# Two-layer network: gated delta net, differential attention, squared-ReLU MLPs, layer norms

A Trainium2 kernel in Tile, and a series of changes to it. Each change is traced through the code, then its result is given.

`kernel_body` queues weight multiplications through `gemm` into `self.plan`, and `run` walks them in steps of a few 128-row slices of a weight matrix. `load_weights` brings each slice in by DMA and splits it into a high and a low F32R part; `product` issues three TensorE matmuls per slice and 512-column group into the PSUM tile `acc[g, t]`, and a callback `evac` reads the sum when the last slice is done. Activations are split the same way and stored transposed, in `xhl` or in `[P, D]` block tiles, so that they serve as the stationary operand. Attention and the delta-rule solve run as small units that `pump` interleaves between matmuls, as `run` does with what `pending` holds; the layer norms run in the `evac` of `residual`. Tile derives the semaphores from the reads and writes of each tile, and `issue_after` adds ordering edges on an engine.

## The inputs

The reference program's inputs, by name, type and shape:

~~~text
x: float32 [1, 256, 2048]
gdn_w_in: float32 [1, 2048, 8224]
gdn_conv_w: float32 [1, 4, 6144]
gdn_a_log: float32 [1, 16]
gdn_dt_bias: float32 [1, 16]
gdn_norm_w: float32 [1, 128]
gdn_w_out: float32 [1, 2048, 2048]
diff_w_q: float32 [1, 2048, 2048]
diff_lambda: float32 [1, 4, 64]
diff_subln_w: float32 [1, 128]
diff_w_o: float32 [1, 2048, 2048]
shared_w_kv: float32 [2048, 4096]
mlp_w_up: float32 [2, 2048, 8192]
mlp_w_down: float32 [2, 8192, 2048]
ln_g: float32 [2, 2, 2048]
ln_b: float32 [2, 2, 2048]
~~~

## The kernel

This version passes the check below.

~~~python
import math
from collections import deque
from contextlib import ExitStack, nullcontext
import concourse.bass as bass
import concourse.tile as tile
from concourse import mybir
from concourse.masks import make_identity
from concourse._compat import with_exitstack
F32 = mybir.dt.float32
F32R = mybir.dt.float32r
I32 = mybir.dt.int32
AF = mybir.ActivationFunctionType
ALU = mybir.AluOpType
AX = mybir.AxisListType
PSUM = bass.MemoryType.PSUM
P = 128
T = 256
NT = T // P
D = 2048
KD = D // P
DFF = 8192
C = 1024
G = 512
NG = C // G
SC = 4
ALPHA = 4.0**0.25
LN_EPS = 1e-5
GDN_EPS = 1e-6
SUBLN_EPS = 1e-5
RSQRT_GUESS = 1593440824.0
class Trunk:
    def __init__(self, ctx, tc):
        self.tc, self.nc = tc, tc.nc
        pool = lambda name, bufs, **kw: ctx.enter_context(tc.tile_pool(name=name, bufs=bufs, **kw))
        nc = self.nc
        self.const = pool("const", 1)
        self.raw = pool("raw", 4)
        self.hi = pool("hi", 6)
        self.lo = pool("lo", 6)
        self.blk_pool = pool("blk", 11)
        self.sm_pool = pool("sm", 8)
        self.tiny = pool("tiny", 3)
        self.dram = pool("dram", 2, space=bass.MemoryType.DRAM)
        self.acc = pool("acc", 4, space=PSUM)
        self.ps_pool = pool("ps", 4, space=PSUM)
        self.plan, self.units, self.chain, self.pending, self.last = [], deque(), deque(), deque(), None
        self.ident = self.const.tile([P, P], F32, name="ident")
        make_identity(nc, self.ident)
        self.xhl = self.const.tile([P, 2, NT, KD, P], F32R, name="xhl")
        self.mask = self.const.tile([P, T], F32, name="mask")
        self.head_w = self.const.tile([P, P], F32, name="head_w")
    def blk(self, dt=F32):
        return self.blk_pool.tile([P, D], dt, name="blk")
    def sm(self, dt=F32):
        return self.sm_pool.tile([P, G], dt, name="sm")
    def ps(self):
        return self.ps_pool.tile([P, G], F32, name="ps")
    def small(self, shape, name, dt=F32):
        return self.tiny.tile([P] + shape, dt, name=name)
    def split(self, hi, lo, src, engine=None):
        self.nc.scalar.copy(hi, src)
        (engine or self.nc.vector).tensor_tensor(lo, src, hi.bitcast(F32), op=ALU.subtract)
    def rsqrt(self, dst, x, shape):
        v = self.nc.vector
        y, t = self.small(shape, "rsq_y"), self.small(shape, "rsq_t")
        v.tensor_scalar(y.bitcast(I32), x.bitcast(I32), -0.5, float(0x5F3759DF), op0=ALU.mult, op1=ALU.add)
        for i in range(3):
            v.tensor_tensor(t, y, y, op=ALU.mult)
            v.scalar_tensor_tensor(t, t, -0.5, x, op0=ALU.mult, op1=ALU.mult)
            v.scalar_tensor_tensor(dst if i == 2 else y, t, 1.5, y, op0=ALU.add, op1=ALU.mult)
    def rsqrt_column(self, dst, x):
        v = self.nc.vector
        y, t = self.small([1], "rsq_y1"), self.small([1], "rsq_t1")
        a = -(8192.0 ** (-1.0 / 27.0))
        guess = RSQRT_GUESS - 2.0**31
        v.tensor_scalar(y.bitcast(I32), x.bitcast(I32), -0.5, guess, op0=ALU.mult, op1=ALU.add)
        for i, c in enumerate((3 * a**2, 12 * a**6, 768 * a**18)):
            v.scalar_tensor_tensor(t, y, x, y, op0=ALU.mult, op1=ALU.mult)
            last = v.scalar_tensor_tensor(dst if i == 2 else y, t, c, y, op0=ALU.subtract, op1=ALU.mult)
        return last
    def after(self, ins):
        return self.tc.issue_after(ins.ins) if ins is not None else nullcontext()
    def x_stat(self, k, part, t):
        return self.xhl[:, part, t, k]
    @staticmethod
    def act_stat(act):
        return lambda k, part, t: Trunk.act_view(act[k // 4])[:, part, t, k % 4]
    def gemm(self, nk, wsrc, stat, evac, pre=None, rate=1, need=None, cuts=None):
        self.plan.append((nk, wsrc, stat, evac, pre, rate, need, cuts or [SC] * (nk // SC)))
    def run(self):
        steps = [(i, sum(gm[7][:n]), c) for i, gm in enumerate(self.plan) for n, c in enumerate(gm[7])]
        loaded, self.hold = {}, None
        self.load_weights(loaded, *steps[0])
        acc = {}
        for j, (i, s, n) in enumerate(steps):
            nk, _, stat, evac, pre, rate, need, _ = self.plan[i]
            if s == 0:
                acc = {}
                if pre is not None:
                    pre()
            if need is not None:
                need(s)
            ws = loaded.pop((i, s))
            for t in range(NT):
                turns = [(g,) for g in range(NG)] if s + n >= nk and t == NT - 1 else [range(NG)]
                for gs in turns:
                    for n_, (k, wh, wl) in enumerate(ws):
                        self.product(acc, k, nk, t, gs, wh, wl, stat)
                        if n_ and self.pending:
                            fn, args = self.pending.popleft()
                            with self.after(self.last):
                                fn(*args)
                    if s + n >= nk:
                        for g in gs:
                            evac(g, t, acc[g, t])
                if t == 0 and j + 1 < len(steps):
                    with self.after(self.hold):
                        self.load_weights(loaded, *steps[j + 1], self.hold is not None)
                    self.hold = None
                self.pump(rate)
    def load_weights(self, loaded, i, s, n, share=False):
        wsrc = self.plan[i][1]
        ws = []
        for k in range(s, s + n):
            wr = self.raw.tile([P, C], F32, name="wr")
            self.nc.sync.dma_start(wr, wsrc(k))
            wh = self.hi.tile([P, C], F32R, name="wh")
            wl = self.lo.tile([P, C], F32R, name="wl")
            self.split(wh, wl, wr, self.nc.gpsimd if share and k % 2 else None)
            ws.append((k, wh, wl))
        loaded[i, s] = ws
    def product(self, acc, k, nk, t, gs, wh, wl, stat):
        xh, xl = stat(k, 0, t), stat(k, 1, t)
        for g in gs:
            if k == 0:
                acc[g, t] = self.acc.tile([P, G], F32, name="acc")
            ps = acc[g, t]
            c = slice(g * G, (g + 1) * G)
            mm = self.nc.tensor.matmul
            mm(ps, xh, wh[:, c], start=(k == 0), stop=False)
            mm(ps, xh, wl[:, c], start=False, stop=False)
            self.last = mm(ps, xl, wh[:, c], start=False, stop=(k == nk - 1))
    def later(self, fn, *args):
        self.units.append((fn, args))
    def soon(self, fn, *args):
        self.pending.append((fn, args))
    def pump(self, n):
        if self.chain:
            fn, args = self.chain.popleft()
            fn(*args)
        while n > 0 and self.units:
            fn, args = self.units.popleft()
            fn(*args)
            n -= 1
    def drain(self):
        while self.units or self.chain:
            self.pump(1)
    def transpose4(self, src):
        pt = self.ps().rearrange("p (i q) -> p i q", i=4)
        for i in range(4):
            self.nc.tensor.transpose(pt[:, i], src[:, i * P : (i + 1) * P], self.ident)
        return pt
    def to_features(self, src, dst, t):
        self.split(dst[:, 0, t], dst[:, 1, t], self.transpose4(src))
    @staticmethod
    def act_view(a):
        return a.rearrange("p (s t k q) -> p s t k q", s=2, t=NT, k=4)
    @staticmethod
    def cols(w, c0, r0=0):
        return lambda k: w[r0 + k * P : r0 + (k + 1) * P, c0 : c0 + C]
    def load_rows(self, x):
        r = [self.blk() for _ in range(NT)]
        for t in range(NT):
            for c in (slice(0, C), slice(C, D)):
                self.nc.scalar.dma_start(r[t][:, c], x[t * P : (t + 1) * P, c])
        return r
    def load_x(self, x):
        r = [self.blk() for _ in range(NT)]
        cut = lambda q: slice(q * G, (q + 1) * G)
        def turn(t, q):
            with self.after(self.last):
                self.to_features(r[t][:, cut(q)], self.xhl[:, :, :, q * 4 : q * 4 + 4], t)
        for c in (cut(0), slice(G, D)):
            for t in range(NT):
                self.nc.scalar.dma_start(r[t][:, c], x[t * P : (t + 1) * P, c])
        for q in range(D // G):
            for t in range(NT):
                if q == 0:
                    turn(t, q)
                else:
                    self.later(turn, t, q)
    def ln_load(self, ln):
        nc = self.nc
        ln["g"], ln["b"] = self.blk(), self.blk()
        nc.gpsimd.dma_start(ln["g"], ln["g_src"].partition_broadcast(P))
        nc.gpsimd.dma_start(ln["b"], ln["b_src"].partition_broadcast(P))
        ln["st"] = [self.small([4, 6], "ln_st") for _ in range(NT)]
    def ln_stats(self, ln, t):
        v = self.nc.vector
        mv, rs = self.small([2], "ln_mv"), self.small([1], "ln_rs")
        v.bn_aggr(mv, ln["st"][t].rearrange("p q s -> p (q s)"))
        v.tensor_scalar(rs, mv[:, 1:2], LN_EPS, None, op0=ALU.add)
        rr = self.small([1], "ln_rr")
        ln["end"] = self.rsqrt_column(rr, rs)
        ln["mv", t], ln["rs", t] = mv, rr
    def ln_apply(self, ln, t, q):
        v = self.nc.vector
        c = slice(q * G, (q + 1) * G)
        xc = self.r[t][:, c]
        v.scalar_tensor_tensor(xc, xc, ln["mv", t][:, 0:1], ln["g"][:, c], op0=ALU.subtract, op1=ALU.mult)
        v.scalar_tensor_tensor(xc, xc, ln["rs", t], ln["b"][:, c], op0=ALU.mult, op1=ALU.add)
        if ln["out"] is None:
            self.to_features(xc, self.xhl[:, :, :, q * 4 : q * 4 + 4], t)
        else:
            self.nc.sync.dma_start(ln["out"][t * P : (t + 1) * P, c], xc)
    def ln_finish(self, ln, t, own):
        nc = self.nc
        shift = self.small([1], "ln_sh")
        nc.vector.scalar_tensor_tensor(shift, ln["mv", t][:, 0:1], -1.0, ln["rs", t], op0=ALU.mult, op1=ALU.mult)
        for q in range(own, D // G):
            c = slice(q * G, (q + 1) * G)
            xc = self.r[t][:, c]
            nc.scalar.activation(xc, xc, AF.Identity, bias=shift, scale=ln["rs", t])
            nc.gpsimd.tensor_tensor(xc, xc, ln["g"][:, c], op=ALU.mult)
            nc.gpsimd.tensor_tensor(xc, xc, ln["b"][:, c], op=ALU.add)
            nc.scalar.dma_start(ln["out"][t * P : (t + 1) * P, c], xc)
        for q in range(own):
            self.ln_apply(ln, t, q)
    def residual(self, n, alpha, ln=None):
        def ev(gi, t, ps):
            q = n * NG + gi
            rc = self.r[t][:, q * G : (q + 1) * G]
            self.nc.vector.scalar_tensor_tensor(rc, rc, alpha, ps, op0=ALU.mult, op1=ALU.add)
            if ln is not None:
                self.nc.vector.bn_stats(ln["st"][t][:, q], rc)
                if q == D // G - 1:
                    self.ln_stats(ln, t)
                    with self.after(ln["end"]):
                        if ln["out"] is not None:
                            self.ln_finish(ln, t, 2 + t)
                        elif t == 0:
                            self.ln_apply(ln, 0, 0)
                            self.ln_apply(ln, 0, 1)
                        else:
                            self.ln_apply(ln, 1, 0)
                            self.ln_apply(ln, 1, 1)
                            for n_ in range(2, D // G):
                                self.ln_apply(ln, 0, n_)
                                self.ln_apply(ln, 1, n_)
                    self.hold = ln["end"]
        return ev
    @staticmethod
    def ends(n):
        return [5, 5, 6] if n == D // C - 1 else None
    def project_out(self, w, act, g, b, pre=None, need=None, out=None):
        ln = dict(g_src=g, b_src=b, out=out)
        def before():
            if pre is not None:
                pre()
            self.ln_load(ln)
        for n in range(D // C):
            self.gemm(
                KD, self.cols(w, n * C), self.act_stat(act), self.residual(n, ALPHA, ln),
                pre=before if n == 0 else None, need=need if n == 0 else None, cuts=self.ends(n),
            )
    def mlp(self, w_up, w_down, g, b, out=None):
        NQ = 4
        FQ = DFF // NQ
        ln = dict(g_src=g, b_src=b, out=out)
        for f in range(NQ):
            h = []
            def up(n, h=h):
                def ev(gi, t, ps):
                    if t == 0:
                        h.append(self.blk(F32R))
                    a = self.sm()
                    self.nc.scalar.activation(a, ps, AF.Relu)
                    self.nc.vector.tensor_tensor(a, a, a, op=ALU.mult)
                    self.soon(self.to_features, a, self.act_view(h[n * NG + gi]), t)
                return ev
            last = f == NQ - 1
            for n in range(FQ // C):
                self.gemm(
                    KD, self.cols(w_up, f * FQ + n * C), self.x_stat, up(n), cuts=[6, 5, 5] if f == n == 0 else None
                )
            for n in range(D // C):
                self.gemm(
                    FQ // P, self.cols(w_down, n * C, f * FQ), self.act_stat(h),
                    self.residual(n, ALPHA if f == 0 else 1.0, ln if last else None),
                    pre=(lambda: self.ln_load(ln)) if last and n == 0 else None,
                    cuts=self.ends(n) if last else None,
                )
    def gated_deltanet(self, x, w_in, conv_w, a_log, dt_bias, norm_w, w_out, g, b, out=None):
        nc = self.nc
        v_ = nc.vector
        NH, DK, HH = 16, 128, 8
        one = self.const
        mask = self.mask
        after = one.tile([P, P], F32R, name="g_after")
        ones = one.tile([P, P], F32R, name="g_ones")
        col1 = one.tile([P, 1], F32, name="g_col1")
        cw = one.tile([P, 4 * 48 + 80], F32, name="g_cw")[:, : 4 * 48]
        nw = self.head_w
        beta = one.tile([P, NT, NH], F32, name="g_beta")
        gl = one.tile([P, 2, NT, NH], F32R, name="g_g")
        st = dict(act=[])
        def constants():
            nc.gpsimd.memset(mask, 1.0)
            nc.gpsimd.affine_select(
                out=mask[:, :P], in_=mask[:, :P], compare_op=ALU.is_ge, fill=0.0, base=0,
                pattern=[[1, P]], channel_multiplier=-1,
            )
            v_.tensor_scalar(after, mask[:, :P], -1.0, 1.0, op0=ALU.mult, op1=ALU.add)
            v_.tensor_copy(ones, mask[:, P:])
            nc.gpsimd.memset(col1, 1.0)
            nc.gpsimd.dma_start(nw, norm_w.partition_broadcast(P))
            v_.tensor_scalar(nw, nw, 0.5, None, op0=ALU.mult)
            taps = conv_w.rearrange("j (c p) -> (j c) p", p=P)
            ct = self.sm()
            nc.gpsimd.dma_start(ct[:, :P], taps[:P])
            nc.gpsimd.dma_start(ct[:64, P : 2 * P], taps[P:])
            self.later(tap_columns, ct)
        def tap_columns(ct):
            pt = self.ps()
            nc.tensor.transpose(pt[:, :P], ct[:, :P], self.ident)
            nc.tensor.transpose(pt[:, P : P + 64], ct[:64, P : 2 * P], self.ident[:64, :64])
            v_.tensor_copy(cw, pt[:, :192])
        def gates():
            wr, wh, wl = self.sm(), self.blk(F32R), self.blk(F32R)
            w4 = lambda a: a.rearrange("p (k c n) -> p k c n", k=KD, c=4)
            nc.gpsimd.dma_start(
                wr.rearrange("p (k n) -> p k n", n=2 * NH),
                w_in[:, 4 * D : 4 * D + 2 * NH].rearrange("(k p) n -> p k n", p=P),
            )
            self.split(w4(wh), w4(wl), wr.rearrange("p (k c n) -> p k c n", k=KD, c=1).broadcast_to([P, KD, 4, 2 * NH]))
            pg = self.ps()
            pv4 = pg.rearrange("p (s t q) -> p s t q", s=2, t=NT)
            for k in range(KD):
                xk = self.xhl[:, :, :, k]
                c = slice(k * P, (k + 1) * P)
                nc.tensor.matmul(pv4, wh[:, c], xk, start=(k == 0), stop=False, skip_group_check=True)
                nc.tensor.matmul(pv4[:, 0], wl[:, c], xk[:, 0], start=False, stop=(k == KD - 1), skip_group_check=True)
            gt = self.sm()
            nc.scalar.copy(gt[:, T:], pg[:, T:])
            v_.tensor_tensor(gt[:, :T], pg[:, :T], gt[:, T:], op=ALU.add)
            ps = self.ps()
            for t in range(NT):
                nc.tensor.transpose(
                    ps[:, t * 2 * NH : (t + 1) * 2 * NH], gt[: 2 * NH, t * P : (t + 1) * P], self.ident[: 2 * NH, : 2 * NH]
                )
            pv = ps[:, : NT * 2 * NH].rearrange("p (t c n) -> p t c n", t=NT, c=2)
            nc.scalar.activation(beta, pv[:, :, 0], AF.Tanh, scale=0.5)
            v_.tensor_scalar(beta, beta, 0.5, 0.5, op0=ALU.mult, op1=ALU.add)
            w = self.sm()[:, : 6 * NT * NH].rearrange("p (w t n) -> p w t n", w=6, t=NT)
            al = w[:, 5]
            nc.gpsimd.dma_start(al[:, 0], a_log.partition_broadcast(P))
            nc.gpsimd.dma_start(al[:, 1], dt_bias.partition_broadcast(P))
            xa, e, s, s2, p = (w[:, i] for i in range(5))
            v_.tensor_tensor(xa, pv[:, :, 1], al[:, 1:2].broadcast_to([P, NT, NH]), op=ALU.add)
            v_.tensor_scalar(s, xa, -1.0, None, op0=ALU.mult)
            v_.tensor_tensor(s, s, xa, op=ALU.min)
            nc.scalar.activation(e, s, AF.Exp)
            nc.scalar.activation(al[:, 0], al[:, 0], AF.Exp)
            v_.tensor_scalar(s, e, 2.0, None, op0=ALU.add)
            v_.reciprocal(s, s)
            v_.tensor_tensor(s, s, e, op=ALU.mult)
            v_.tensor_tensor(s2, s, s, op=ALU.mult)
            v_.tensor_scalar(p, s2, 2.0 / 17, 2.0 / 15, op0=ALU.mult, op1=ALU.add)
            for n in (13, 11, 9, 7, 5, 3, 1):
                v_.tensor_tensor(p, p, s2, op=ALU.mult)
                v_.tensor_scalar(p, p, 2.0 / n, None, op0=ALU.add)
            v_.tensor_tensor(p, p, s, op=ALU.mult)
            v_.scalar_tensor_tensor(p, xa, 0.0, p, op0=ALU.max, op1=ALU.add)
            v_.scalar_tensor_tensor(p, p, -1.0, al[:, 0:1].broadcast_to([P, NT, NH]), op0=ALU.mult, op1=ALU.mult)
            v_.tensor_copy(gl[:, 0], p)
            v_.tensor_tensor(gl[:, 1], p, gl[:, 0].bitcast(F32), op=ALU.subtract)
        def conv(raw, h, ct, dst):
            y = self.sm().rearrange("p (i t) -> p i t", i=2)
            for i in range(2):
                u, w = raw[:, h + i], lambda j: cw[:, j * 48 + ct + i : j * 48 + ct + i + 1]
                v_.tensor_scalar(y[:, i], u, w(3), None, op0=ALU.mult)
                for j in (2, 1, 0):
                    d = 3 - j
                    v_.scalar_tensor_tensor(y[:, i, d:], u[:, : T - d], w(j), y[:, i, d:], op0=ALU.mult, op1=ALU.add)
            th = raw[:, h : h + 2]
            nc.scalar.activation(th, y, AF.Tanh, scale=0.5)
            v_.scalar_tensor_tensor(dst, th, 1.0, y, op0=ALU.add, op1=ALU.mult)
        def qk_unit(raw, h, ct, dst, S):
            conv(raw, h, ct + h, dst[:, h : h + 2])
            sq = self.sm()
            nc.scalar.activation(sq.rearrange("p (i t) -> p i t", i=2), dst[:, h : h + 2], AF.Square)
            pn = self.ps()
            for i in range(2):
                for t in range(NT):
                    c = t * 2 + i
                    o = i * T + t * P
                    nc.tensor.matmul(pn[:, c : c + 1], sq[:, o : o + P], col1, start=True, stop=True)
            v_.tensor_scalar(
                S[:, :, h : h + 2], pn[:, :4].rearrange("p (t i) -> p t i", t=NT), 4 * GDN_EPS, None, op0=ALU.add
            )
        def v_unit(raw, h, ct, rv, rsc):
            vT = self.sm()
            conv(raw, h, ct + h, vT.rearrange("p (i t) -> p i t", i=2))
            pt = self.transpose4(vT)
            for i in range(2):
                for t in range(NT):
                    nc.scalar.activation(rv[:, t, h + i], pt[:, i * 2 + t], AF.Copy, scale=rsc[:, t, h + i : h + i + 1])
        def channels(a, gi, t, raw):
            nc.scalar.copy(raw[:, gi * 4 : gi * 4 + 4, t * P : (t + 1) * P], self.transpose4(a))
        def scalars(hf, H):
            rk = self.small([NT, HH], "g_rk")
            self.rsqrt(rk, hf["Sk"], [NT, HH])
            hf["c"] = self.small([NT, HH], "g_c")
            hf["rsc"] = self.small([NT, HH], "g_rsc")
            hf["so"] = self.small([NT, HH], "g_so")
            v_.tensor_tensor(hf["c"], rk, rk, op=ALU.mult)
            v_.tensor_tensor(hf["c"], hf["c"], beta[:, :, H : H + HH], op=ALU.mult)
            v_.scalar_tensor_tensor(hf["rsc"], hf["Sk"], 0.25, rk, op0=ALU.mult, op1=ALU.mult)
            self.rsqrt(hf["so"], hf["Sq"], [NT, HH])
            v_.tensor_scalar(hf["so"], hf["so"], 2 * DK**-0.5, None, op0=ALU.mult)
        def score(hf, H, h):
            if h == 0:
                hf["U1"] = self.blk().rearrange("p (h t) -> p h t", h=HH)
                hf["A1"] = self.blk().rearrange("p (h t) -> p h t", h=HH)
                hf["UA2"] = self.blk().rearrange("p (c h t) -> p c h t", c=2, h=HH)
            E1 = [self.sm(F32R).rearrange("p (i t) -> p i t", i=2) for _ in range(2)]
            E2 = self.sm(F32R).rearrange("p (s i t) -> p s i t", s=2, i=2)
            for s in range(2):
                for i in range(2):
                    n = H + h + i
                    gs = gl[:, s].bitcast(F32)
                    v_.tensor_scalar(E1[s][:, i], mask, gs[:, 0, n : n + 1], None, op0=ALU.mult)
                    v_.tensor_scalar(E2[:, s, i], mask[:, :P], gs[:, 1, n : n + 1], None, op0=ALU.mult)
            d1 = self.ps().rearrange("p (i t) -> p i t", i=2)
            d2 = self.ps()[:, : 2 * P].rearrange("p (i t) -> p i t", i=2)
            mm = nc.tensor.matmul
            mm(d1, after, E1[0], start=True, stop=False, skip_group_check=True)
            mm(d1, after, E1[1], start=False, stop=False, skip_group_check=True)
            mm(d1[:, :, P:], ones, E2[:, 0], start=False, stop=False, skip_group_check=True)
            mm(d1[:, :, P:], ones, E2[:, 1], start=False, stop=True, skip_group_check=True)
            mm(d2, after, E2[:, 0], start=True, stop=False)
            mm(d2, after, E2[:, 1], start=False, stop=True)
            D1 = self.sm().rearrange("p (i t) -> p i t", i=2)
            D2 = self.sm()[:, : 2 * P].rearrange("p (i t) -> p i t", i=2)
            nc.scalar.activation(D1, d1, AF.Exp)
            nc.scalar.activation(D2, d2, AF.Exp)
            for m in (D1[:, :, :P], D2):
                nc.gpsimd.affine_select(
                    out=m, in_=m, compare_op=ALU.is_ge, fill=0.0, base=0, pattern=[[0, 2], [1, P]], channel_multiplier=-1
                )
            kT, qT, c = hf["k"], hf["q"], hf["c"]
            for i in range(2):
                n = h + i
                p1 = self.ps().rearrange("p (c t) -> p c t", c=2)
                p2 = self.ps()[:, : 2 * P].rearrange("p (c t) -> p c t", c=2)
                for j, m in enumerate((kT, qT)):
                    mm(p1[:, j], kT[:, n, :P], m[:, n], start=True, stop=True)
                    mm(p2[:, j], kT[:, n, P:], m[:, n, P:], start=True, stop=True)
                for j, m in enumerate((hf["U1"], hf["A1"])):
                    v_.scalar_tensor_tensor(m[:, n], p1[:, j], c[:, 0, n : n + 1], D1[:, i], op0=ALU.mult, op1=ALU.mult)
                    v_.scalar_tensor_tensor(
                        hf["UA2"][:, j, n], p2[:, j], c[:, 1, n : n + 1], D2[:, i], op0=ALU.mult, op1=ALU.mult
                    )
        def inv_gather(hf):
            hf["inv"] = self.blk()
            buf = self.dram.tile([4, 2, HH, 32, 32], F32, name="g_blocks")
            for bb in range(4):
                rows = slice(32 * bb, 32 * bb + 32)
                for blk in range(2):
                    src = hf["U1"] if blk == 0 else hf["UA2"][:, 0]
                    nc.gpsimd.dma_start(buf[bb, blk].rearrange("h j i -> j h i"), src[rows, :, rows])
            nc.gpsimd.dma_start(hf["inv"][:64, :C], buf.rearrange("b c h j i -> (b c h) (j i)"))
            hf["t"] = self.sm()
            X = hf["inv"][:64, C:]
            v_.memset(X, 0.0)
            v_.memset(X[:, ::33], 1.0)
        def inv_rows(hf, j0, j1):
            Gp = hf["inv"][:64, :C].rearrange("p (j i) -> p j i", j=32)
            X = hf["inv"][:64, C:].rearrange("p (i c) -> p i c", i=32)
            for j in range(j0, j1):
                n = 31 - j
                t0 = j % 2 * 256
                t = hf["t"][:64, t0 : t0 + n * (j + 1)].rearrange("p (i c) -> p i c", i=n)
                v_.tensor_tensor(
                    t,
                    Gp[:, j, j + 1 :].unsqueeze(2).broadcast_to([64, n, j + 1]),
                    X[:, j : j + 1, : j + 1].broadcast_to([64, n, j + 1]),
                    op=ALU.mult,
                )
                xs = X[:, j + 1 :, : j + 1]
                v_.tensor_tensor(xs, xs, t, op=ALU.subtract)
        def inv_scatter(hf):
            X = hf["inv"][:64, C:].rearrange("p (i c) -> p i c", i=32)
            hf["Z"] = self.blk()
            nc.gpsimd.memset(hf["Z"], 0.0)
            Zv = hf["Z"].rearrange("p (n c) -> p n c", c=P)
            buf = self.dram.tile([4, 2 * HH, 32, 32], F32, name="g_inverses")
            nc.gpsimd.dma_start(buf.rearrange("b n i c -> (b n) (i c)"), X.rearrange("p i c -> p (i c)"))
            for bb in range(4):
                rows = slice(32 * bb, 32 * bb + 32)
                nc.gpsimd.dma_start(Zv[rows, :, rows], buf[bb].rearrange("n i c -> i n c"))
        def inv_flip(hf):
            hf["Y"] = self.blk()
            v_.transpose(hf["Y"], hf["Z"])
        def inv_merge(hf):
            Z = hf["Z"].rearrange("p (n c) -> p n c", c=P)
            Y = hf["Y"].rearrange("p (n c) -> p n c", c=P)
            U = lambda n: hf["U1"][:, n] if n < HH else hf["UA2"][:, 0, n - HH]
            mm = nc.tensor.matmul
            for w, r0 in ((32, 0), (32, 64), (64, 0)):
                a, b_ = slice(r0, r0 + w), slice(r0 + w, r0 + 2 * w)
                per = G // w
                for n0 in range(0, 2 * HH, per):
                    N = range(n0, n0 + per)
                    cs = lambda n: slice((n - n0) * w, (n - n0 + 1) * w)
                    tp, ts = self.ps(), self.sm()
                    for n in N:
                        mm(tp[b_, cs(n)], U(n)[a, b_], Z[a, n, a], start=True, stop=True)
                    nc.scalar.copy(ts[b_], tp[b_])
                    yp = self.ps()
                    for n in N:
                        mm(yp[a, cs(n)], ts[b_, cs(n)], Y[b_, n, b_], start=True, stop=True)
                    v_.tensor_scalar(
                        Y[a, n0 : n0 + per, b_], yp[a].rearrange("p (n c) -> p n c", c=w), -1.0, None, op0=ALU.mult
                    )
                    if w == 32 and r0 == 0:
                        zp = self.ps()
                        for n in N:
                            mm(zp[b_, cs(n)], Y[b_, n, b_], ts[b_, cs(n)], start=True, stop=True)
                        v_.tensor_scalar(
                            Z[b_, n0 : n0 + per, a], zp[b_].rearrange("p (n c) -> p n c", c=w), -1.0, None, op0=ALU.mult
                        )
        def solve(hf, gi, H):
            Y = hf["Y"].rearrange("p (n c) -> p n c", c=P)
            rv = hf["r"]
            mm = nc.tensor.matmul
            hs = slice(gi * 4, gi * 4 + 4)
            ps4 = lambda: self.ps().rearrange("p (i d) -> p i d", i=4)
            p1 = ps4()
            for i in range(4):
                mm(p1[:, i], Y[:, gi * 4 + i], rv[:, 0, gi * 4 + i], start=True, stop=True)
            nc.scalar.copy(rv[:, 0, hs], p1)
            p2 = ps4()
            for i in range(4):
                h = gi * 4 + i
                mm(p2[:, i], hf["U1"][:, h, P:], rv[:, 0, h], start=True, stop=True)
            v_.tensor_tensor(rv[:, 1, hs], rv[:, 1, hs], p2, op=ALU.subtract)
            p3 = ps4()
            for i in range(4):
                mm(p3[:, i], Y[:, HH + gi * 4 + i], rv[:, 1, gi * 4 + i], start=True, stop=True)
            nc.scalar.copy(rv[:, 1, hs], p3)
            for t in range(NT):
                po = ps4()
                for i in range(4):
                    h = gi * 4 + i
                    mm(po[:, i], hf["A1"][:, h, t * P : (t + 1) * P], rv[:, 0, h], start=True, stop=(t == 0))
                    if t == 1:
                        mm(po[:, i], hf["UA2"][:, 1, h], rv[:, 1, h], start=False, stop=True)
                so = hf["so"][:, t, hs]
                ss, f = self.small([4], "g_ss"), self.small([4], "g_f")
                junk = self.sm().rearrange("p (i d) -> p i d", i=4)
                for i in range(4):
                    nc.scalar.activation(junk[:, i], po[:, i], AF.Square, accum_out=ss[:, i : i + 1])
                v_.tensor_tensor(ss, ss, so, op=ALU.mult)
                v_.scalar_tensor_tensor(ss, ss, 1.0 / DK, so, op0=ALU.mult, op1=ALU.mult)
                v_.tensor_scalar(ss, ss, GDN_EPS, None, op0=ALU.add)
                self.rsqrt(f, ss, [4])
                v_.tensor_tensor(f, f, so, op=ALU.mult)
                for i in range(4):
                    c0 = (H + gi * 4 + i) * DK
                    v_.scalar_tensor_tensor(
                        st["o"][t][:, c0 : c0 + DK], po[:, i], f[:, i : i + 1], nw, op0=ALU.mult, op1=ALU.mult
                    )
        def start_inverse(hf):
            rest = [(lambda *a: None, (hf,))]
            rows = [(lambda hf, j=j: inv_rows(hf, j, min(j + 6, 31)), (hf,)) for j in range(0, 31, 6)]
            self.chain.extend([(inv_gather, (hf,))] + rest * 3 + rows)
            self.chain.extend([(inv_scatter, (hf,))] + rest * 2 + [(inv_flip, (hf,))] + rest + [(inv_merge, (hf,))])
        def start_solve(hf, H):
            self.chain.extend((solve, (hf, g_, H)) for g_ in range(NG))
        def half(hh):
            hf, H = {}, hh * HH
            def ev_for(name, ct):
                def ev(gi, t, ps):
                    if (gi, t) == (0, 0):
                        hf["raw"] = self.blk().rearrange("p (h t) -> p h t", h=HH)
                    a = self.sm()
                    nc.scalar.copy(a, ps)
                    if (gi, t) == (NG - 1, NT - 1):
                        turned(gi, t, a)
                    else:
                        self.soon(turned, gi, t, a)
                def turned(gi, t, a):
                    channels(a, gi, t, hf["raw"])
                    if (gi, t) == (NG - 1, NT - 1):
                        follow()
                def follow():
                    if name == "v":
                        hf["r"] = self.blk().rearrange("p (t h d) -> p t h d", t=NT, h=HH)
                        for h in range(0, HH, 2):
                            self.later(v_unit, hf["raw"], h, ct, hf["r"], hf["rsc"])
                        if hh == 0:
                            st["o"] = [self.blk() for _ in range(NT)]
                        self.later(start_solve, hf, H)
                        return
                    hf[name] = self.blk().rearrange("p (h t) -> p h t", h=HH)
                    hf["S" + name] = self.small([NT, HH], "g_S" + name)
                    for h in range(0, HH, 2):
                        self.later(qk_unit, hf["raw"], h, ct, hf[name], hf["S" + name])
                    if name == "q":
                        self.later(scalars, hf, H)
                        for h in range(0, HH, 2):
                            self.later(score, hf, H, h)
                        self.later(start_inverse, hf)
                return ev
            for name, c0, ct in (("k", D, 16), ("q", 0, 0), ("v", 2 * D, 32)):
                pre = None
                if hh == 0 and name == "k":
                    pre = constants
                if hh == 0 and name == "q":
                    pre = gates
                self.gemm(KD, self.cols(w_in, c0 + H * DK), self.x_stat, ev_for(name, ct + H), pre=pre, rate=2)
        def gate(n):
            def ev(gi, t, ps):
                q = n * NG + gi
                th = self.sm()
                nc.scalar.activation(th, ps, AF.Tanh, scale=0.5)
                v_.scalar_tensor_tensor(th, th, 1.0, ps, op0=ALU.add, op1=ALU.mult)
                v_.tensor_tensor(th, th, st["o"][t][:, q * G : (q + 1) * G], op=ALU.mult)
                if t == 0:
                    st["act"].append(self.blk(F32R))
                self.soon(self.to_features, th, self.act_view(st["act"][q]), t)
            return ev
        half(0)
        half(1)
        for n in range(2):
            self.gemm(
                KD, self.cols(w_in, 3 * D + n * C), self.x_stat, gate(n), rate=2,
                need=(lambda s: self.drain() if s == KD - SC else None) if n == 1 else None,
            )
        def rows():
            self.r = self.load_rows(x)
        self.project_out(w_out, st["act"], g, b, pre=rows, out=out)
    def diff_attention(self, w_kv, w_q, lam_params, subln_w, w_o, g, b, out=None):
        nc = self.nc
        DK, DV = 64, 128
        scale = DK**-0.5
        lambda_init = 0.8 - 0.6 * math.exp(-0.3)
        one = self.const
        nlam = one.tile([P, 1], F32, name="nlam")
        sw, mask = self.head_w, self.mask
        st = dict(aT=[], act=[])
        def constants():
            lp = self.sm()[:, : 4 * DK].rearrange("p (a d) -> p a d", a=4)
            nc.gpsimd.dma_start(lp.rearrange("p a d -> p (a d)"), lam_params.rearrange("a d -> (a d)").partition_broadcast(P))
            lps = self.small([2], "lps")
            nc.vector.tensor_tensor(lp[:, 0], lp[:, 0], lp[:, 1], op=ALU.mult)
            nc.vector.tensor_tensor(lp[:, 1], lp[:, 2], lp[:, 3], op=ALU.mult)
            nc.vector.tensor_reduce(lps, lp[:, :2], axis=AX.X, op=ALU.add)
            nc.scalar.activation(lps, lps, AF.Exp)
            nc.vector.tensor_tensor(nlam, lps[:, 1:2], lps[:, 0:1], op=ALU.subtract)
            nc.vector.tensor_scalar(nlam, nlam, -lambda_init, None, op0=ALU.add)
            nc.gpsimd.dma_start(sw, subln_w.partition_broadcast(P))
            nc.vector.tensor_scalar(sw, sw, 1.0 - lambda_init, None, op0=ALU.mult)
            nc.gpsimd.memset(mask, 0.0)
            nc.gpsimd.affine_select(
                out=mask[:, P:], in_=mask[:, P:], compare_op=ALU.is_ge, fill=-3e38, base=0,
                pattern=[[-1, P]], channel_multiplier=1,
            )
        def heads(name, follow=None):
            def ev(gi, t, ps):
                if (gi, t) == (0, 0):
                    st[name] = self.blk().rearrange("p (h t) -> p h t", h=8)
                a = self.sm()
                nc.scalar.copy(a, ps)
                self.soon(turned, gi, t, a)
            def turned(gi, t, a):
                nc.vector.tensor_copy(st[name][:, gi * 4 : gi * 4 + 4, t * P : (t + 1) * P], self.transpose4(a))
                if follow is not None and (gi, t) == (NG - 1, NT - 1):
                    follow()
            return ev
        def prob(hh, h, t, kb):
            i = (hh * 8 + h) * 3 + t + kb
            return i // 16, slice(i % 16 * P, i % 16 * P + P)
        def score(kT, qT, hh, h, t):
            if hh == 0 and h == 0 and t == 0:
                st["aT"] = [self.blk() for _ in range(3)]
            L = (t + 1) * P
            s = [self.ps().rearrange("p (i k) -> p i k", i=2) for c in range(2)]
            e = [self.sm().rearrange("p (i k) -> p i k", i=2) for c in range(2)]
            for i in range(2):
                for c in range(2):
                    cc = slice(c * DK, (c + 1) * DK)
                    nc.tensor.matmul(
                        s[c][:, i, :L], qT[cc, h + i, t * P : (t + 1) * P], kT[cc, h + i, :L], start=True, stop=True
                    )
            m = self.small([4], "m")
            z = self.small([4], "z")
            for c in range(2):
                for i in range(2):
                    j = c * 2 + i
                    nc.vector.tensor_tensor_reduce(
                        e[c][:, i, :L], s[c][:, i, :L], mask[:, T - L :], 1.0, -3e38, ALU.add, ALU.max, m[:, j : j + 1]
                    )
            nc.vector.tensor_scalar(m, m, -scale, None, op0=ALU.mult)
            for c in range(2):
                for i in range(2):
                    j = c * 2 + i
                    nc.scalar.activation(
                        e[c][:, i, :L], e[c][:, i, :L], AF.Exp, bias=m[:, j : j + 1], scale=scale,
                        accum_out=z[:, j : j + 1],
                    )
            nc.vector.reciprocal(z, z)
            nc.vector.tensor_scalar(z[:, 2:], z[:, 2:], nlam, None, op0=ALU.mult)
            pa = self.ps().rearrange("p (i q) -> p i q", i=4)
            for i in range(2):
                p0 = e[0][:, i, :L]
                nc.vector.tensor_scalar(p0, p0, z[:, i : i + 1], None, op0=ALU.mult)
                nc.vector.scalar_tensor_tensor(p0, e[1][:, i, :L], z[:, 2 + i : 3 + i], p0, op0=ALU.mult, op1=ALU.add)
                for kb in range(t + 1):
                    n = i * (t + 1) + kb
                    nc.tensor.transpose(pa[:, n], e[0][:, i, kb * P : (kb + 1) * P], self.ident)
                    b_, c_ = prob(hh, h + i, t, kb)
                    nc.scalar.copy(st["aT"][b_][:, c_], pa[:, n])
        def values(hh, gi, t, v):
            po = self.ps().rearrange("p (i d) -> p i d", i=4)
            for i in range(4):
                h = gi * 4 + i
                for kb in range(t + 1):
                    b_, c_ = prob(hh, h, t, kb)
                    nc.tensor.matmul(
                        po[:, i], st["aT"][b_][:, c_], v[:, kb, h * DV : (h + 1) * DV], start=(kb == 0), stop=(kb == t)
                    )
            ss = self.small([4], "ss")
            o = self.sm()
            ov = o.rearrange("p (h d) -> p h d", h=4)
            for i in range(4):
                nc.scalar.activation(ov[:, i], po[:, i], AF.Square, accum_out=ss[:, i : i + 1])
            nc.vector.tensor_scalar(ss, ss, 1.0 / DV, SUBLN_EPS, op0=ALU.mult, op1=ALU.add)
            self.rsqrt(ss, ss, [4])
            for i in range(4):
                nc.vector.scalar_tensor_tensor(ov[:, i], po[:, i], ss[:, i : i + 1], sw, op0=ALU.mult, op1=ALU.mult)
            if t == 0:
                st["act"].append(self.blk(F32R))
            self.to_features(o, self.act_view(st["act"][hh * NG + gi]), t)
        def q_heads(hh):
            def follow():
                for h in range(0, 8, 2):
                    for tt in range(NT):
                        self.later(score, st["k"], st["q"], hh, h, tt)
            return heads("q", follow)
        def v_rows(hh):
            def ev(gi, t, ps):
                if (gi, t) == (0, 0):
                    st["v"] = self.blk().rearrange("p (t c) -> p t c", t=NT)
                nc.scalar.copy(st["v"][:, t, gi * G : (gi + 1) * G], ps)
                if (gi, t) == (NG - 1, NT - 1):
                    for g_ in range(NG):
                        for tt in range(NT):
                            self.later(values, hh, g_, tt, st["v"])
            return ev
        for hh in range(2):
            self.gemm(
                KD, self.cols(w_kv, hh * C), self.x_stat, heads("k"), pre=constants if hh == 0 else None,
                cuts=[6, 5, 5] if hh == 0 else None,
            )
            self.gemm(KD, self.cols(w_q, hh * C), self.x_stat, q_heads(hh))
        for hh in range(2):
            self.gemm(KD, self.cols(w_kv, D + hh * C), self.x_stat, v_rows(hh))
        self.project_out(
            w_o, st["act"], g, b, need=lambda s: self.drain() if s == 8 else None, out=out
        )
@with_exitstack
def kernel_body(
    ctx, tc, x, gdn_w_in, gdn_conv_w, gdn_a_log, gdn_dt_bias, gdn_norm_w, gdn_w_out, diff_w_q, diff_lambda,
    diff_subln_w, diff_w_o, shared_w_kv, mlp_w_up, mlp_w_down, ln_g, ln_b, out,
):
    tk = Trunk(ctx, tc)
    tk.load_x(x[0])
    tk.gated_deltanet(
        x[0], gdn_w_in[0], gdn_conv_w[0], gdn_a_log[0], gdn_dt_bias[0], gdn_norm_w[0], gdn_w_out[0], ln_g[0, 0], ln_b[0, 0]
    )
    tk.mlp(mlp_w_up[0], mlp_w_down[0], ln_g[0, 1], ln_b[0, 1])
    tk.diff_attention(
        shared_w_kv, diff_w_q[0], diff_lambda[0], diff_subln_w[0], diff_w_o[0], ln_g[1, 0], ln_b[1, 0]
    )
    tk.mlp(mlp_w_up[1], mlp_w_down[1], ln_g[1, 1], ln_b[1, 1], out[0])
    tk.run()
_INS = [
    "x", "gdn_w_in", "gdn_conv_w", "gdn_a_log", "gdn_dt_bias", "gdn_norm_w", "gdn_w_out", "diff_w_q", "diff_lambda",
    "diff_subln_w", "diff_w_o", "shared_w_kv", "mlp_w_up", "mlp_w_down", "ln_g", "ln_b",
]
_OUTS = [((1, 256, 2048), "float32")]
def kernel(**inputs):
    import numpy as _np
    import concourse.bacc as _bacc
    import concourse.tile as _tile
    from concourse import mybir as _mybir
    from concourse.bass_utils import run_bass_kernel_spmd as _run
    nc = _bacc.Bacc("TRN2", target_bir_lowering=False, num_devices=1)
    arrays, args = {}, []
    for name in _INS:
        a = _np.ascontiguousarray(inputs[name])
        arrays[f"in_{name}_dram"] = a
        args.append(nc.dram_tensor(f"in_{name}_dram", a.shape, _mybir.dt.from_np(a.dtype), kind="ExternalInput").ap())
    for i, (shape, dtype) in enumerate(_OUTS):
        dt = _mybir.dt.from_np(_np.dtype(dtype))
        args.append(nc.dram_tensor(f"out_{i}_dram", shape, dt, kind="ExternalOutput").ap())
    with _tile.TileContext(nc) as tc:
        kernel_body(tc, *args)
    r = _run(nc, [arrays], core_ids=[0])
    got = tuple(r.results[0][f"out_{i}_dram"] for i in range(len(_OUTS)))
    return got[0]
~~~

## The check

Each version is built for the chip and then run in the instruction-level simulator with its race detector on. The run must end, and the outputs must be finite and agree with the reference within bounds. A version can fail by a data race (a PSUM bank conflict among them), a semaphore race, a deadlock, NaN or inf, wrong values, a read of memory that it has not written, or a refusal by the build. The simulator fills memory that was never written with NaN and refuses most reads of bytes that still belong to an earlier tile. Tile gives a tile its slot at its first write; tiles of one tag take their slots in the order in which the code first writes them, while other ready work may be reordered; a deadlock over slots is found when the kernel is built.

## Change 1, to the kernel above

~~~diff
--- before.py
+++ after.py
@@ -83,8 +83,8 @@
     def x_stat(self, k, part, t):
         return self.xhl[:, part, t, k]
     @staticmethod
-    def act_stat(act):
-        return lambda k, part, t: Trunk.act_view(act[k // 4])[:, part, t, k % 4]
+    def act_stat(act, view=None):
+        return lambda k, part, t: (view or Trunk.act_view)(act[k // 4])[:, part, t, k % 4]
     def gemm(self, nk, wsrc, stat, evac, pre=None, rate=1, need=None, cuts=None):
         self.plan.append((nk, wsrc, stat, evac, pre, rate, need, cuts or [SC] * (nk // SC)))
     def run(self):
@@ -135,11 +135,10 @@
             if k == 0:
                 acc[g, t] = self.acc.tile([P, G], F32, name="acc")
             ps = acc[g, t]
-            c = slice(g * G, (g + 1) * G)
             mm = self.nc.tensor.matmul
-            mm(ps, xh, wh[:, c], start=(k == 0), stop=False)
-            mm(ps, xh, wl[:, c], start=False, stop=False)
-            self.last = mm(ps, xl, wh[:, c], start=False, stop=(k == nk - 1))
+            mm(ps, xh, wh[:, g], start=(k == 0), stop=False)
+            mm(ps, xh, wl[:, g], start=False, stop=False)
+            self.last = mm(ps, xl, wh[:, g], start=False, stop=(k == nk - 1))
     def later(self, fn, *args):
         self.units.append((fn, args))
     def soon(self, fn, *args):
@@ -165,6 +164,12 @@
     @staticmethod
     def act_view(a):
         return a.rearrange("p (s t k q) -> p s t k q", s=2, t=NT, k=4)
+    @staticmethod
+    def act_turned(a):
+        return Trunk.act_view(a)[:, :, :, :, ::-1]
+    @staticmethod
+    def act_woven(a):
+        return a.rearrange("p (s t q k) -> p s t k q", s=2, t=NT, k=4)
     @staticmethod
     def cols(w, c0, r0=0):
         return lambda k: w[r0 + k * P : r0 + (k + 1) * P, c0 : c0 + C]
@@ -269,6 +274,7 @@
         ln = dict(g_src=g, b_src=b, out=out)
         for f in range(NQ):
             h = []
+            view = self.act_turned if out is None else self.act_woven
             def up(n, h=h):
                 def ev(gi, t, ps):
                     if t == 0:
@@ -276,7 +282,7 @@
                     a = self.sm()
                     self.nc.scalar.activation(a, ps, AF.Relu)
                     self.nc.vector.tensor_tensor(a, a, a, op=ALU.mult)
-                    self.soon(self.to_features, a, self.act_view(h[n * NG + gi]), t)
+                    self.soon(self.to_features, a, view(h[n * NG + gi]), t)
                 return ev
             last = f == NQ - 1
             for n in range(FQ // C):
@@ -285,7 +291,7 @@
                 )
             for n in range(D // C):
                 self.gemm(
-                    FQ // P, self.cols(w_down, n * C, f * FQ), self.act_stat(h),
+                    FQ // P, self.cols(w_down, n * C, f * FQ), self.act_stat(h, view),
                     self.residual(n, ALPHA if f == 0 else 1.0, ln if last else None),
                     pre=(lambda: self.ln_load(ln)) if last and n == 0 else None,
                     cuts=self.ends(n) if last else None,
~~~

The change indexes `wh` and `wl` by `g` in `product`, and gives `mlp` either an `act_turned` or an `act_woven` view for writing and reading `h`. Two things are to be checked: whether the views through which `to_features` writes `h` and `act_stat` reads it are the same in each `mlp`, and whether `wh[:, g]` and `wl[:, g]` select the `G` columns of group `g` from what `load_weights` stores.

In `mlp`, `view` depends on `out` alone, so it is one function for all four values of `f`. The call without `out` takes `act_turned`, the call with `out[0]` takes `act_woven`. The writer is `self.to_features, a, view(h[n * NG + gi]), t` and the reader is `self.act_stat(h, view)`. Turned, element (s, t, k, q) lies at s·1024 + t·512 + k·128 + 127 − q for both; woven, at s·1024 + t·512 + 4q + k for both. Writer and reader agree.

`load_weights` allocates `wh` and `wl` as `[P, C]`, 128 by 1024, and appends those tiles ungrouped to `ws`. With `NG` = 2, `g` is 0 or 1, so `wh[:, g]` is a single column, number 0 or 1, and not 512 columns.

The Trainium skill, "TensorE: Matmul & The Clock Gate", gives a matmul as `lhsT.T @ rhs`, so one moving column yields one output column. `ps` has `G` = 512. The very first `mm(ps, xh, wh[:, g], start=(k == 0), stop=False)`, in the first planned `gemm`, pairs one column with 512, and the build cannot accept it.

Verdict: the build refuses it.

Result: the version was refused by the build.

~~~text
AssertionError: matmul output free dimension mismatch: expected 1 (rhs free dimension), but got 512
  line 816, in kernel: kernel_body(tc, *args)
  line 794, in kernel_body: tk.run()
  line 108, in run: self.product(acc, k, nk, t, gs, wh, wl, stat)
  line 139, in product: mm(ps, xh, wh[:, g], start=(k == 0), stop=False)
~~~

## Change 2, to the kernel above

This one passes the check and is taken as given; later changes start from it.

~~~diff
--- before.py
+++ after.py
@@ -165,6 +165,9 @@
     @staticmethod
     def act_view(a):
         return a.rearrange("p (s t k q) -> p s t k q", s=2, t=NT, k=4)
+    @staticmethod
+    def act_woven(a):
+        return a.rearrange("p (s t q k) -> p s t k q", s=2, t=NT, k=4)
     @staticmethod
     def cols(w, c0, r0=0):
         return lambda k: w[r0 + k * P : r0 + (k + 1) * P, c0 : c0 + C]
~~~

## Change 3, on top of change 2

~~~diff
--- before.py
+++ after.py
@@ -83,17 +83,17 @@
     def x_stat(self, k, part, t):
         return self.xhl[:, part, t, k]
     @staticmethod
-    def act_stat(act):
-        return lambda k, part, t: Trunk.act_view(act[k // 4])[:, part, t, k % 4]
-    def gemm(self, nk, wsrc, stat, evac, pre=None, rate=1, need=None, cuts=None):
-        self.plan.append((nk, wsrc, stat, evac, pre, rate, need, cuts or [SC] * (nk // SC)))
+    def act_stat(act, view=None):
+        return lambda k, part, t: (view or Trunk.act_view)(act[k // 4])[:, part, t, k % 4]
+    def gemm(self, nk, wsrc, stat, evac, pre=None, rate=1, need=None, cuts=None, turned=False):
+        self.plan.append((nk, wsrc, stat, evac, pre, rate, need, cuts or [SC] * (nk // SC), turned))
     def run(self):
         steps = [(i, sum(gm[7][:n]), c) for i, gm in enumerate(self.plan) for n, c in enumerate(gm[7])]
         loaded, self.hold = {}, None
         self.load_weights(loaded, *steps[0])
         acc = {}
         for j, (i, s, n) in enumerate(steps):
-            nk, _, stat, evac, pre, rate, need, _ = self.plan[i]
+            nk, _, stat, evac, pre, rate, need, *_ = self.plan[i]
             if s == 0:
                 acc = {}
                 if pre is not None:
@@ -126,6 +126,12 @@
             self.nc.sync.dma_start(wr, wsrc(k))
             wh = self.hi.tile([P, C], F32R, name="wh")
             wl = self.lo.tile([P, C], F32R, name="wl")
+            if self.plan[i][8]:
+                wh, wl = (w.rearrange("p (g c) -> p g c", g=NG)[:, :, ::-1] for w in (wh, wl))
+                wr = wr.rearrange("p (g c) -> p g c", g=NG)
+            else:
+                wh, wl = (w.rearrange("p (g c) -> p g c", g=NG) for w in (wh, wl))
+                wr = wr.rearrange("p (g c) -> p g c", g=NG)
             self.split(wh, wl, wr, self.nc.gpsimd if share and k % 2 else None)
             ws.append((k, wh, wl))
         loaded[i, s] = ws
@@ -135,11 +141,10 @@
             if k == 0:
                 acc[g, t] = self.acc.tile([P, G], F32, name="acc")
             ps = acc[g, t]
-            c = slice(g * G, (g + 1) * G)
             mm = self.nc.tensor.matmul
-            mm(ps, xh, wh[:, c], start=(k == 0), stop=False)
-            mm(ps, xh, wl[:, c], start=False, stop=False)
-            self.last = mm(ps, xl, wh[:, c], start=False, stop=(k == nk - 1))
+            mm(ps, xh, wh[:, g], start=(k == 0), stop=False)
+            mm(ps, xh, wl[:, g], start=False, stop=False)
+            self.last = mm(ps, xl, wh[:, g], start=False, stop=(k == nk - 1))
     def later(self, fn, *args):
         self.units.append((fn, args))
     def soon(self, fn, *args):
@@ -272,6 +277,7 @@
         ln = dict(g_src=g, b_src=b, out=out)
         for f in range(NQ):
             h = []
+            view = self.act_view if out is None else self.act_woven
             def up(n, h=h):
                 def ev(gi, t, ps):
                     if t == 0:
@@ -288,10 +294,10 @@
                 )
             for n in range(D // C):
                 self.gemm(
-                    FQ // P, self.cols(w_down, n * C, f * FQ), self.act_stat(h),
+                    FQ // P, self.cols(w_down, n * C, f * FQ), self.act_stat(h, view),
                     self.residual(n, ALPHA if f == 0 else 1.0, ln if last else None),
                     pre=(lambda: self.ln_load(ln)) if last and n == 0 else None,
-                    cuts=self.ends(n) if last else None,
+                    cuts=self.ends(n) if last else None, turned=out is None,
                 )
     def gated_deltanet(self, x, w_in, conv_w, a_log, dt_bias, norm_w, w_out, g, b, out=None):
         nc = self.nc
~~~

The change stores `wh` and `wl` as grouped views, reversed within each group for the first-form `mlp` down-projections, and passes a `view` to `act_stat` for `h`. Two things are to be checked: whether `split` writes and `product` reads `wh` and `wl` through one same view, and whether `up` writes `h` in the layout that `act_stat(h, view)` reads in both `mlp` calls.

`gemm` now stores nine fields; `self.plan[i][8]` is `turned` and `gm[7]` is still `cuts`. For `turned`, `split` writes through `[:, :, ::-1]`, so column c of group g of `wr` lands at g·512 + 511 − c, in `wh` and in `wl`. `ws` keeps those same reversed views, and `wh[:, g]` in `product` returns the 512 columns in the order of `wr`. Without `turned`, both sides use g·512 + c. The weights come out right in both branches.

`up` writes `h` through `self.act_view(h[n * NG + gi])`, which puts block k, token q at k·128 + q inside each 512-element (s, t) part. `act_stat(h, view)` reads through `view`. In the call without `out` that is `act_view`, and the positions match. In the call with `out[0]` it is `act_woven`, which reads 4q + k.

For k = 1, q = 1 the reader takes position 5, where the writer put block 0, token 5. All 512 positions are written, so the numbers are finite, but the down-projections of that `mlp` multiply most weight rows by values of other features or other tokens, and the output is wrong.

Verdict: it gives wrong values.

Result: the version gave wrong values.

~~~text
output 0 (1, 256, 2048): relative error 4.863e-01 (under 2e-2 is asked for); farthest at (0, 17, 1617): 1.6936252117156982 for -0.5993616580963135
~~~

## Change 4, on top of change 2

~~~diff
--- before.py
+++ after.py
@@ -83,17 +83,17 @@
     def x_stat(self, k, part, t):
         return self.xhl[:, part, t, k]
     @staticmethod
-    def act_stat(act):
-        return lambda k, part, t: Trunk.act_view(act[k // 4])[:, part, t, k % 4]
-    def gemm(self, nk, wsrc, stat, evac, pre=None, rate=1, need=None, cuts=None):
-        self.plan.append((nk, wsrc, stat, evac, pre, rate, need, cuts or [SC] * (nk // SC)))
+    def act_stat(act, view=None):
+        return lambda k, part, t: (view or Trunk.act_view)(act[k // 4])[:, part, t, k % 4]
+    def gemm(self, nk, wsrc, stat, evac, pre=None, rate=1, need=None, cuts=None, turned=False):
+        self.plan.append((nk, wsrc, stat, evac, pre, rate, need, cuts or [SC] * (nk // SC), turned))
     def run(self):
         steps = [(i, sum(gm[7][:n]), c) for i, gm in enumerate(self.plan) for n, c in enumerate(gm[7])]
         loaded, self.hold = {}, None
         self.load_weights(loaded, *steps[0])
         acc = {}
         for j, (i, s, n) in enumerate(steps):
-            nk, _, stat, evac, pre, rate, need, _ = self.plan[i]
+            nk, _, stat, evac, pre, rate, need, *_ = self.plan[i]
             if s == 0:
                 acc = {}
                 if pre is not None:
@@ -126,6 +126,12 @@
             self.nc.sync.dma_start(wr, wsrc(k))
             wh = self.hi.tile([P, C], F32R, name="wh")
             wl = self.lo.tile([P, C], F32R, name="wl")
+            if self.plan[i][8]:
+                wh, wl = (w.rearrange("p (g c) -> p g c", g=NG)[:, :, ::-1] for w in (wh, wl))
+                wr = wr.rearrange("p (g c) -> p g c", g=NG)
+            else:
+                wh, wl = (w.rearrange("p (g c) -> p g c", g=NG) for w in (wh, wl))
+                wr = wr.rearrange("p (g c) -> p g c", g=NG)
             self.split(wh, wl, wr, self.nc.gpsimd if share and k % 2 else None)
             ws.append((k, wh, wl))
         loaded[i, s] = ws
@@ -135,11 +141,10 @@
             if k == 0:
                 acc[g, t] = self.acc.tile([P, G], F32, name="acc")
             ps = acc[g, t]
-            c = slice(g * G, (g + 1) * G)
             mm = self.nc.tensor.matmul
-            mm(ps, xh, wh[:, c], start=(k == 0), stop=False)
-            mm(ps, xh, wl[:, c], start=False, stop=False)
-            self.last = mm(ps, xl, wh[:, c], start=False, stop=(k == nk - 1))
+            mm(ps, xh, wh[:, g], start=(k == 0), stop=False)
+            mm(ps, xh, wl[:, g], start=False, stop=False)
+            self.last = mm(ps, xl, wh[:, g], start=False, stop=(k == nk - 1))
     def later(self, fn, *args):
         self.units.append((fn, args))
     def soon(self, fn, *args):
@@ -272,6 +277,7 @@
         ln = dict(g_src=g, b_src=b, out=out)
         for f in range(NQ):
             h = []
+            view = self.act_view if out is None else self.act_woven
             def up(n, h=h):
                 def ev(gi, t, ps):
                     if t == 0:
@@ -279,7 +285,7 @@
                     a = self.sm()
                     self.nc.scalar.activation(a, ps, AF.Relu)
                     self.nc.vector.tensor_tensor(a, a, a, op=ALU.mult)
-                    self.soon(self.to_features, a, self.act_view(h[n * NG + gi]), t)
+                    self.soon(self.to_features, a, view(h[n * NG + gi]), t)
                 return ev
             last = f == NQ - 1
             for n in range(FQ // C):
@@ -288,10 +294,10 @@
                 )
             for n in range(D // C):
                 self.gemm(
-                    FQ // P, self.cols(w_down, n * C, f * FQ), self.act_stat(h),
+                    FQ // P, self.cols(w_down, n * C, f * FQ), self.act_stat(h, view),
                     self.residual(n, ALPHA if f == 0 else 1.0, ln if last else None),
                     pre=(lambda: self.ln_load(ln)) if last and n == 0 else None,
-                    cuts=self.ends(n) if last else None,
+                    cuts=self.ends(n) if last else None, turned=out is None,
                 )
     def gated_deltanet(self, x, w_in, conv_w, a_log, dt_bias, norm_w, w_out, g, b, out=None):
         nc = self.nc
~~~

The change groups `wh` and `wl` by `g`, reverses their columns for down-projections where `out is None`, and uses one `view` for `h` in `up` and `act_stat`. Two things are to be checked: whether `to_features` and `act_stat` address each element of `h` at the same place under `act_woven`, and whether `product` reads `wh` and `wl` in the column order of `wr` when `turned` is set.

`to_features` fills `dst[:, 0, t]` and `dst[:, 1, t]` from `transpose4`, whose index i is the block k. In the call with `out[0]`, `dst` is `view(h[n * NG + gi])` with `act_woven`, so block k, token q goes to s·1024 + t·512 + 4q + k. For k in 0..3 and q in 0..127 this covers 512 distinct positions. `act_stat(h, view)` indexes the same rearrangement with `[:, part, t, k % 4]` and reads 4q + k with step 4. The call without `out` uses `act_view` on both sides, k·128 + q. `project_out` passes no view, and its tiles are written and read by `act_view`. Each element is addressed at one place.

`turned` is field 8 of the plan entry, and `cuts` stays field 7. With it set, `split` writes column c of group g of `wr` at g·512 + 511 − c in `wh`; the subtraction reads `hi` through that view and writes `wl` in the same order. `ws` holds the reversed views, so `wh[:, g]` and `wl[:, g]` are 512 columns wide and give column c at index c. The output columns therefore keep the order of `wr`.

Verdict: it passes the check.

Result: the version passed the check.
